# Feed-forward tail: later landing of the last bounced block for the second position tile, with the matching silu buffer, split order and down-projection waits

A Trainium2 kernel in raw Bass, reviewed for correctness before it was run.

## The reference

~~~python
import math
import jax, jax.numpy as jnp
from jax import lax
import numpy as np
D_MODEL = 1024
BATCH = 1
SEQ = 256
DEPTH = 2
N_A_LAYERS = DEPTH // 2
N_B_LAYERS = DEPTH - N_A_LAYERS
DIFF_HEADS = 8
DIFF_SUB_DIM = D_MODEL // (2 * DIFF_HEADS)
DIFF_V_DIM = 2 * DIFF_SUB_DIM
SWA_Q_HEADS = 16
SWA_KV_HEADS = 2
SWA_HEAD_DIM = D_MODEL // SWA_Q_HEADS
SWA_GROUP = SWA_Q_HEADS // SWA_KV_HEADS
SWA_KV_WIDTH = SWA_KV_HEADS * SWA_HEAD_DIM
WINDOW = 128
BLOCK = 128
D_FF = 2816
ROPE_THETA = 500000.0
ROT_DIM = SWA_HEAD_DIM // 4
NORM_EPS = 1e-5
kernel_name = "yoco_diffattn_swa_sink_macaron"
def rms_norm(x, g):
    xf = x.astype(jnp.float32)
    y = xf * lax.rsqrt(jnp.mean(xf * xf, axis=-1, keepdims=True) + NORM_EPS)
    return (y * g.astype(jnp.float32)).astype(x.dtype)
def rope_tables(positions):
    inv_freq = ROPE_THETA ** (-jnp.arange(0, ROT_DIM, 2, dtype=jnp.float32) / ROT_DIM)
    ang = positions.astype(jnp.float32)[..., None] * inv_freq
    return jnp.cos(ang), jnp.sin(ang)
def apply_partial_rope(x, cos, sin):
    half = cos.shape[-1]
    rot = 2 * half
    bshape = cos.shape[:2] + (1,) * (x.ndim - 3) + (half,)
    c = cos.reshape(bshape).astype(x.dtype)
    s = sin.reshape(bshape).astype(x.dtype)
    x1 = x[..., :half]
    x2 = x[..., half:rot]
    return jnp.concatenate([x1 * c - x2 * s, x2 * c + x1 * s, x[..., rot:]], axis=-1)
def swiglu(x, w_gate, w_up, w_down):
    return (jax.nn.silu(x @ w_gate) * (x @ w_up)) @ w_down
def diff_attention(u, w_qkv, w_o, lq1, lk1, lq2, lk2, g_sub, cos, sin, lambda_init):
    B, S, _ = u.shape
    nblk = S // BLOCK
    qkv = u @ w_qkv
    q, k, v = jnp.split(qkv, [D_MODEL, 2 * D_MODEL], axis=-1)
    q = apply_partial_rope(q.reshape(B, S, DIFF_HEADS, 2, DIFF_SUB_DIM), cos, sin)
    k = apply_partial_rope(k.reshape(B, S, DIFF_HEADS, 2, DIFF_SUB_DIM), cos, sin)
    v = v.reshape(B, S, DIFF_HEADS, DIFF_V_DIM)
    f32 = jnp.float32
    lam = (jnp.exp(jnp.sum(lq1.astype(f32) * lk1.astype(f32)))
           - jnp.exp(jnp.sum(lq2.astype(f32) * lk2.astype(f32))) + lambda_init)
    scale = DIFF_SUB_DIM ** -0.5
    q_blocks = q.reshape(B, nblk, BLOCK, DIFF_HEADS, 2, DIFF_SUB_DIM).transpose(1, 0, 2, 3, 4, 5)
    key_idx = jnp.arange(S)
    def one_block(args):
        q_blk, blk = args
        s = jnp.einsum('bqhcd,bkhcd->bhcqk', q_blk, k).astype(f32) * scale
        q_idx = blk * BLOCK + jnp.arange(BLOCK)
        causal = key_idx[None, :] <= q_idx[:, None]
        p = jax.nn.softmax(jnp.where(causal, s, -jnp.inf), axis=-1)
        a = p[:, :, 0] - lam * p[:, :, 1]
        return jnp.einsum('bhqk,bkhe->bqhe', a.astype(v.dtype), v)
    o = lax.map(one_block, (q_blocks, jnp.arange(nblk)))
    o = o.transpose(1, 0, 2, 3, 4).reshape(B, S, DIFF_HEADS, DIFF_V_DIM)
    o = rms_norm(o, g_sub) * (1.0 - lambda_init)
    return o.reshape(B, S, D_MODEL) @ w_o
def banded(t):
    B, S = t.shape[:2]
    tb = t.reshape(B, S // BLOCK, BLOCK, SWA_KV_HEADS, SWA_HEAD_DIM)
    prev = jnp.concatenate([jnp.zeros_like(tb[:, :1]), tb[:, :-1]], axis=1)
    return jnp.concatenate([prev, tb], axis=2)
def shared_kv(h, g_kv, w_k, b_k, w_v, b_v, cos, sin):
    B, S, _ = h.shape
    u = rms_norm(h, g_kv)
    k = apply_partial_rope((u @ w_k + b_k).reshape(B, S, SWA_KV_HEADS, SWA_HEAD_DIM), cos, sin)
    v = (u @ w_v + b_v).reshape(B, S, SWA_KV_HEADS, SWA_HEAD_DIM)
    return banded(k), banded(v)
def band_mask(nblk):
    i = jnp.arange(BLOCK)[:, None]
    j = jnp.arange(2 * BLOCK)[None, :]
    dist = i + BLOCK - j
    in_win = (dist >= 0) & (dist < WINDOW)
    has_prev = (jnp.arange(nblk) > 0)[:, None, None]
    return in_win[None] & (has_prev | (j >= BLOCK)[None])
def swa_sink_attention(u, w_q, b_q, sinks, w_o, b_o, k_band, v_band, cos, sin):
    B, S, _ = u.shape
    nblk = S // BLOCK
    q = apply_partial_rope((u @ w_q + b_q).reshape(B, S, SWA_Q_HEADS, SWA_HEAD_DIM), cos, sin)
    q = q.reshape(B, nblk, BLOCK, SWA_KV_HEADS, SWA_GROUP, SWA_HEAD_DIM)
    f32 = jnp.float32
    s = jnp.einsum('bnqhgd,bnkhd->bnhgqk', q, k_band).astype(f32) * (SWA_HEAD_DIM ** -0.5)
    mask = band_mask(nblk)[None, :, None, None]
    s = jnp.where(mask, s, -jnp.inf)
    sink = sinks.astype(f32).reshape(1, 1, SWA_KV_HEADS, SWA_GROUP, 1, 1)
    m = jnp.maximum(jnp.max(s, axis=-1, keepdims=True), sink)
    p = jnp.exp(s - m)
    p = p / (jnp.sum(p, axis=-1, keepdims=True) + jnp.exp(sink - m))
    o = jnp.einsum('bnhgqk,bnkhd->bnqhgd', p.astype(v_band.dtype), v_band)
    return o.reshape(B, S, D_MODEL) @ w_o + b_o
def setup_inputs(seed: int = 0) -> dict:
    key = jax.random.key(seed)
    ks = iter(jax.random.split(key, 40))
    f32 = jnp.float32
    def dense(shape, fan_in):
        return jax.random.normal(next(ks), shape, f32) * (fan_in ** -0.5)
    def gain(shape):
        return 1.0 + 0.02 * jax.random.normal(next(ks), shape, f32)
    def small(shape, s):
        return s * jax.random.normal(next(ks), shape, f32)
    x = jax.random.normal(next(ks), (BATCH, SEQ, D_MODEL), f32)
    offsets = jax.random.randint(next(ks), (BATCH, 1), 0, 4096, dtype=jnp.int32)
    positions = jnp.arange(SEQ, dtype=jnp.int32)[None, :] + offsets
    return {
        "x": x,
        "positions": positions,
        "ln_ffn1": gain((DEPTH, D_MODEL)),
        "ffn1_w_gate": dense((DEPTH, D_MODEL, D_FF), D_MODEL),
        "ffn1_w_up": dense((DEPTH, D_MODEL, D_FF), D_MODEL),
        "ffn1_w_down": dense((DEPTH, D_FF, D_MODEL), D_FF),
        "ln_mix": gain((DEPTH, D_MODEL)),
        "ln_ffn2": gain((DEPTH, D_MODEL)),
        "ffn2_w_gate": dense((DEPTH, D_MODEL, D_FF), D_MODEL),
        "ffn2_w_up": dense((DEPTH, D_MODEL, D_FF), D_MODEL),
        "ffn2_w_down": dense((DEPTH, D_FF, D_MODEL), D_FF),
        "a_w_qkv": dense((N_A_LAYERS, D_MODEL, 3 * D_MODEL), D_MODEL),
        "a_w_o": dense((N_A_LAYERS, D_MODEL, D_MODEL), D_MODEL),
        "a_lambda_q1": small((N_A_LAYERS, DIFF_SUB_DIM), 0.1),
        "a_lambda_k1": small((N_A_LAYERS, DIFF_SUB_DIM), 0.1),
        "a_lambda_q2": small((N_A_LAYERS, DIFF_SUB_DIM), 0.1),
        "a_lambda_k2": small((N_A_LAYERS, DIFF_SUB_DIM), 0.1),
        "a_subln": gain((N_A_LAYERS, DIFF_V_DIM)),
        "b_w_q": dense((N_B_LAYERS, D_MODEL, D_MODEL), D_MODEL),
        "b_b_q": small((N_B_LAYERS, D_MODEL), 0.02),
        "b_sinks": small((N_B_LAYERS, SWA_Q_HEADS), 0.5),
        "b_w_o": dense((N_B_LAYERS, D_MODEL, D_MODEL), D_MODEL),
        "b_b_o": small((N_B_LAYERS, D_MODEL), 0.02),
        "kv_norm": gain((D_MODEL,)),
        "kv_w_k": dense((D_MODEL, SWA_KV_WIDTH), D_MODEL),
        "kv_b_k": small((SWA_KV_WIDTH,), 0.02),
        "kv_w_v": dense((D_MODEL, SWA_KV_WIDTH), D_MODEL),
        "kv_b_v": small((SWA_KV_WIDTH,), 0.02),
        "final_norm": gain((D_MODEL,)),
    }
def reference(x, positions, ln_ffn1, ffn1_w_gate, ffn1_w_up, ffn1_w_down, ln_mix, ln_ffn2,
              ffn2_w_gate, ffn2_w_up, ffn2_w_down, a_w_qkv, a_w_o, a_lambda_q1, a_lambda_k1,
              a_lambda_q2, a_lambda_k2, a_subln, b_w_q, b_b_q, b_sinks, b_w_o, b_b_o,
              kv_norm, kv_w_k, kv_b_k, kv_w_v, kv_b_v, final_norm):
    cos, sin = rope_tables(positions)
    h = x
    k_band = None
    v_band = None
    for layer in range(DEPTH):
        h = h + 0.5 * swiglu(rms_norm(h, ln_ffn1[layer]), ffn1_w_gate[layer],
                             ffn1_w_up[layer], ffn1_w_down[layer])
        u = rms_norm(h, ln_mix[layer])
        if layer < N_A_LAYERS:
            a = layer
            lambda_init = 0.8 - 0.6 * math.exp(-0.3 * layer)
            h = h + diff_attention(u, a_w_qkv[a], a_w_o[a], a_lambda_q1[a], a_lambda_k1[a],
                                   a_lambda_q2[a], a_lambda_k2[a], a_subln[a], cos, sin,
                                   lambda_init)
        else:
            b = layer - N_A_LAYERS
            h = h + swa_sink_attention(u, b_w_q[b], b_b_q[b], b_sinks[b], b_w_o[b], b_b_o[b],
                                       k_band, v_band, cos, sin)
        h = h + 0.5 * swiglu(rms_norm(h, ln_ffn2[layer]), ffn2_w_gate[layer],
                             ffn2_w_up[layer], ffn2_w_down[layer])
        if layer == N_A_LAYERS - 1:
            k_band, v_band = shared_kv(h, kv_norm, kv_w_k, kv_b_k, kv_w_v, kv_b_v, cos, sin)
    return rms_norm(h, final_norm)
_drawn_inputs = setup_inputs
def setup_inputs(seed=0):
    import zlib
    import numpy as np
    out = dict(_drawn_inputs(seed))
    spreads = {}
    factors = {'ln_ffn1': 4.238,
     'ln_ffn2': 6.343,
     'a_subln': 4.293,
     'b_b_q': 8.0,
     'b_sinks': 28.689,
     'b_b_o': 31.84,
     'kv_norm': 8.0,
     'kv_b_k': 59.708,
     'kv_b_v': 35.688,
     'final_norm': 7.506}
    for name, (base, spread) in spreads.items():
        noise = np.random.default_rng([zlib.crc32(name.encode()), seed]).standard_normal(out[name].shape)
        drawn = base * np.exp(spread * noise) if base else spread * noise
        out[name] = __import__('jax').numpy.asarray(drawn.astype(out[name].dtype))
    for name, factor in factors.items():
        out[name] = (out[name] * factor).astype(out[name].dtype)
    return out
~~~

## The kernel before

This version passed the check below.

Parts that the change does not touch are left out, as marked.

~~~python
import math
from contextlib import ExitStack
import numpy as np
import concourse.bass as bass
from concourse import mybir
F32 = mybir.dt.float32
F32R = mybir.dt.float32r
BF16 = mybir.dt.bfloat16
I32 = mybir.dt.int32
ALU = mybir.AluOpType
ACT = mybir.ActivationFunctionType
AX = mybir.AxisListType
P = 128
D = 1024
SEQ = 256
FF = 2816
KT = D // P
NPOS = SEQ // P
BANK = 512
UNIT = 2048
UNITS_HELD = 4
CH = 256
N_CHUNK = FF // CH
FT = FF // P
GU_UNITS = 2 * N_CHUNK
DN_UNITS = FT // 2
FFN_UNITS = GU_UNITS + DN_UNITS
H_BLOCKS = N_CHUNK // 2
H_READS = 4
HEADS = 8
HD = 64
ROT = 16
KVW = 128
EPS = 1e-5
THETA = 500000.0
LAMBDA_INIT = 0.8 - 0.6 * math.exp(-0.3 * 0)
SCALE = HD ** -0.5
MASKED = -3.0e38
U_FFN1_0 = 0
U_QKV = U_FFN1_0 + FFN_UNITS
U_WO_A = U_QKV + 12
U_FFN2_0 = U_WO_A + 4
U_KV = U_FFN2_0 + FFN_UNITS
U_FFN1_1 = U_KV + 1
U_WQ = U_FFN1_1 + FFN_UNITS
U_WO_B = U_WQ + 4
U_FFN2_1 = U_WO_B + 4
N_UNITS = U_FFN2_1 + FFN_UNITS
VECS = ["ln_ffn1_0", "ln_mix_0", "ln_ffn2_0", "kv_norm", "ln_ffn1_1", "ln_mix_1", "b_b_q",
        "b_b_o", "ln_ffn2_1", "final_norm"]
VEC_RING = 3
# ... lines 52 to 80 left out
def trunk(nc, a, out):
    with ExitStack() as ctx:
        def sb(name, shape, dt=F32):
            return ctx.enter_context(nc.sbuf_tensor(name, shape, dt))
        def sem(name):
            return ctx.enter_context(nc.semaphore(name))
# ... lines 87 to 91 left out
        with nc.sbuf_tensor("att_1", [P, FT * SEQ], F32) as att_1:
            pass
        hT_hi = sb("hT_hi", [P, FT, SEQ], F32R)
        with nc.sbuf_tensor("att_2", [P, FT * SEQ], F32) as att_2:
# ... lines 96 to 147 left out
        v_a = att_2[:, 0:2 * D].rearrange("p (t n) -> p t n", t=NPOS)
        turned = [silu[:, pos, :, :].rearrange("p j n -> p (j n)") for pos in range(NPOS)]
        bounce = nc.dram_tensor("h_bounce", (NPOS, P, BANK), F32).ap()
        landed = [xn[:, pos, 0:BANK] for pos in range(NPOS)]
# ... lines 152 to 154 left out
        kv_xn = [h[:, :, :].rearrange("p a n -> p (a n)"), att_1[:, 2 * KT * SEQ:2 * KT * SEQ + D]]
        probs = [silu[:, :, :, :].rearrange("p a b n -> p (a b n)"),
                 h[:, :, :].rearrange("p a n -> p (a n)")]
        bank = [ctx.enter_context(nc.psum_tensor(f"bank{b}", [P, BANK], F32)) for b in range(8)]
# ... lines 159 to 177 left out
        s_res = sem("s_res")
        s_silu = sem("s_silu")
        s_turned = [sem(f"s_turned{i}") for i in range(NPOS)]
        s_bounced = [sem(f"s_bounced{i}") for i in range(NPOS)]
        s_hT = [sem(f"s_hT{i}") for i in range(NPOS)]
        s_hT_lo = [sem(f"s_hT_lo{i}") for i in range(NPOS)]
        s_hipart = sem("s_hipart")
        s_ss = sem("s_ss")
# ... lines 186 to 215 left out
        ROUNDS = rounds(0) + rounds(1)
        NORMS = ["ln_ffn1_0", "ln_mix_0", "ln_ffn2_0", "kv_norm", "ln_ffn1_1", "ln_mix_1", "ln_ffn2_1",
                 "final_norm"]
        def xn_count(name, pos):
            if name in ("kv_norm", "ln_ffn1_1"):
                return NPOS * NORMS.index("kv_norm") + 2 * pos + (1 if name == "kv_norm" else 2)
            return NPOS * NORMS.index(name) + pos + 1
        def xn_of(name, pos):
            return kv_xn[pos] if name == "kv_norm" else xn[:, pos, :]
        def x_banks(name, pos):
            if name in ("kv_norm", "ln_ffn1_1"):
                return (4, 5) if name == "kv_norm" else (6, 7)
            return 4 + 2 * pos, 5 + 2 * pos
        def x_parts(name):
            return (hT_hi, hT_lo) if name == "kv_norm" else (xT_hi, xT_lo)
        def w_parts(u):
            if u == U_KV:
                return [f[:, KT:2 * KT, :].rearrange("p k s -> p (k s)") for f in (hT_hi, hT_lo)]
            return [f[:, slot(u), :] for f in (w_hi, w_lo)]
        def half_no(pos, j):
            return NPOS * pos + j + 1
        ROTATED = {"q_a": 0, "k_a": 2 * NPOS, "q_b": 4 * NPOS}
        def rotated(what, pos, j):
            return ROTATED[what] + half_no(pos, j)
        def qk_bank(which, pos, j):
            return acc(1, j) if (which, pos) == (1, 1) else 4 + 2 * (pos if which == 0 else 0) + j
        def o_bank(pos, j):
            return ((acc(0, 0), acc(1, 1)), (4, 6))[pos][j]
        def block_no(f, g):
            return H_BLOCKS * f + g + 1
        def vec_of(name):
            n = VECS.index(name)
            return n % VEC_RING, 16 * (n // VEC_RING + 1)
        filled = {}
        FILLED_PER_TURN = 2
        taken = {}
        def in_sbuf(eng, key):
            b, n = taken[key]
            eng.wait_ge(s_read[b], n)
        LOOP_TURNS = 3
        TABLES = 5
        def half_of(view, u, i):
            return view[:, u, :].rearrange("p (k g c) -> p k g c", k=4, g=2)[:, :, i, :]
        @block.tensor
        def _(pe):
            uses = [0] * 8
            count = [0]
            def take(b, turn=None):
                if turn is not None:
                    pe.wait_ge(s_read[b], turn + uses[b])
                elif uses[b]:
                    pe.wait_ge(s_read[b], uses[b])
                uses[b] += 1
            def fill(mm, key):
# ... lines 270 to 274 left out
            def unit_ready(u, turn=None):
                pe.wait_ge(s_lo, u + 1 if turn is None else turn * UNITS_HELD + (u + 1))
            def columns_pass(u, half, pos, j, key, turn=None):
                if pos == 0:
# ... lines 279 to 282 left out
                for k in range(4):
                    kt = 4 * half + k
                    cols = slice(BANK * k, BANK * (k + 1))
                    for i, (xs, ws) in enumerate(((xT_hi, w_hi), (xT_hi, w_lo), (xT_lo, w_hi))):
                        mm = nc.tensor.matmul(bank[b][:, :], xs[:, kt, own(pos)], ws[:, slot(u), cols],
                                              start=(kt == 0 and i == 0), stop=(kt == KT - 1 and i == 2))
                if pos == 1:
# ... lines 290 to 294 left out
            def last_rows_pass(u, kt0, key):
                for j in range(2):
                    for k in range(2):
                        kt = kt0 + k
                        cols = slice(D * k + BANK * j, D * k + BANK * (j + 1))
                        for i, (lhs, ws) in enumerate(((hT_hi, w_hi), (hT_hi, w_lo), (hT_lo, w_hi))):
                            mm = nc.tensor.matmul(bank[acc(1, j)][:, :], lhs[:, kt, own(1)], ws[:, slot(u), cols],
                                                  start=False, stop=(k == 1 and i == 2))
                    if j == 0:
# ... lines 304 to 306 left out
            def rows_pass(u, kt0, n_kt, pos, lhs_hi, lhs_lo, key):
# ... lines 308 to 312 left out
                for k in range(2):
                    kt = kt0 + k
                    for j in range(2):
                        cols = slice(D * k + BANK * j, D * k + BANK * (j + 1))
                        for i, ws in enumerate((w_hi, w_lo)):
                            nc.tensor.matmul(bank[acc(pos, j)][:, :], lhs_hi[:, kt, own(pos)],
                                             ws[:, slot(u), cols], start=(kt == 0 and i == 0), stop=False)
                    for j in range(2):
                        cols = slice(D * k + BANK * j, D * k + BANK * (j + 1))
                        mm = nc.tensor.matmul(bank[acc(pos, j)][:, :], lhs_lo[:, kt, own(pos)],
                                              w_hi[:, slot(u), cols], start=False, stop=(kt == n_kt - 1))
                if pos == 1:
# ... lines 325 to 330 left out
            def transposes(srcs, b, key, turn=None):
                take(b, turn)
                for i, src in enumerate(srcs):
                    mm = nc.tensor.transpose(bank[b][:, P * i:P * (i + 1)], src, ident[:, :])
                fill(mm, key)
                note(key, b)
            def tiles(view, j):
                return [view[:, BANK * j + P * i:BANK * j + P * (i + 1)] for i in range(4)]
            def x_transposes(name, pos):
                pe.wait_ge(s_xn, xn_count(name, pos))
                for j, b in enumerate(x_banks(name, pos)):
                    transposes(tiles(xn_of(name, pos), j), b, ("xT", name, pos, j))
            def x_ready(name, pos):
                for j in range(2):
                    in_sbuf(pe, ("xT", name, pos, j))
            def h_transposes(pos, f):
                b = acc(pos, 0)
                pe.wait_ge(s_read[b], uses[b])
                transposes([h[:, pos, P * i:P * (i + 1)] for i in range(2)], 4 + 2 * pos, ("hT", f, pos))
            def ffn(f, u0, name, next_name):
# ... lines 351 to 358 left out
                        x_transposes(name, 1)
                    columns_pass(u0 + 4 * g + 3, 1, 0, 1, ("gu", f, g, 1), turn)
                    if g == 0:
                        if name == "ln_ffn1_1":
                            kv_pass(1)
                        x_ready(name, 1)
                    gate_up(4 * g, 1, 0, g, turn)
                    gate_up(4 * g + 2, 1, 1, g, turn)
                    gate_up(4 * g + 4, 0, 0, g + 1, turn)
                x_ready(name, 0)
                gate_up(0, 0, 0, 0)
                turn_of(0)
                at = count[0], list(uses)
                with pe.Fori(0, LOOP_TURNS) as turn:
                    turn_of(1, turn)
                assert count[0] - at[0] == FILLED_PER_TURN
                count[0] += FILLED_PER_TURN * (LOOP_TURNS - 1)
                for b in range(8):
                    uses[b] += (uses[b] - at[1][b]) * (LOOP_TURNS - 1)
                turn_of(4)
                gate_up(20, 1, 0, 5)
                h_transposes(0, f)
                def down(ts, pos):
                    for i in ts:
                        if i == DN_UNITS - 1:
                            pe.wait_ge(s_read[4 + 2 * pos], h_read[pos])
                        rows_pass(u0 + GU_UNITS + i, 2 * i, FT, pos, hT_hi, hT_lo, ("down", f))
                h_read = [uses[4], uses[6] + 1]
                pe.wait_ge(s_hT_lo[0], block_no(f, H_BLOCKS - 1))
                down((0, 1), 0)
                h_transposes(1, f)
                down((2,), 0)
                pe.wait_ge(s_hT_lo[1], block_no(f, H_BLOCKS - 1))
                down((0, 1, 2), 1)
                down((3, 4, 5, 6), 0)
                down((3, 4, 5, 6), 1)
                down((7, 8, 9, 10), 0)
                down((7, 8, 9), 1)
                if next_name:
                    x_transposes(next_name, 0)
                    if next_name == "kv_norm":
                        x_transposes("ln_ffn1_1", 0)
                    down((10,), 1)
                else:
                    last_rows_pass(u0 + FFN_UNITS - 1, FT - 2, ("down", f))
            def kv_pass(pos):
                x_ready("kv_norm", pos)
                if pos == 0:
                    unit_ready(U_KV)
                take(acc(pos, 1))
                note(("kv", pos), acc(pos, 1))
                w, (hi, lo) = 2 * KVW, w_parts(U_KV)
                for kt in range(KT):
                    cols = slice(w * kt, w * (kt + 1))
                    for i, (xs, ws) in enumerate(((hT_hi, hi), (hT_hi, lo), (hT_lo, hi))):
                        mm = nc.tensor.matmul(bank[acc(pos, 1)][:, 0:w], xs[:, kt, own(pos)], ws[:, cols],
                                              start=(kt == 0 and i == 0), stop=(kt == KT - 1 and i == 2))
                if pos == 0:
# ... lines 417 to 419 left out
            def scores(layer, pos, r):
                if layer == 1 and pos == 1 and r == 2:
                    in_sbuf(pe, ("qT_b", 1, 1))
                n, keys = per_bank(pos), P * (pos + 1)
                mask = mask_a if layer == 0 else mask_b
                mask = mask[:, 1 - pos:2, :].rearrange("p b k -> p (b k)").unsqueeze(1).to_broadcast([P, n, keys])
                for b in pair(r):
                    take(b)
                    nc.tensor.matmul(bank[b][:, :].rearrange("p (n k) -> p n k", n=n), identb[:, :], mask,
                                     start=True, stop=False, skip_group_check=True)
                for i in range(n):
                    head = n * r + i
                    for c, b in enumerate(pair(r)):
                        rows = slice(HD * c, HD * (c + 1))
                        kT = kT_a[head // 4][rows, head % 4, 0:keys] if layer == 0 else kT_b[rows, head // 4, 0:keys]
                        mm = nc.tensor.matmul(bank[b][:, keys * i:keys * (i + 1)], qT[rows, head, own(pos)], kT,
                                              start=False, stop=(i == n - 1), skip_group_check=True)
                        if i == n - 1:
                            fill(mm, ("scores", layer, pos, r, c))
                            note(("scores", layer, pos, r, c), b)
            def p_transposes(layer, pos, r):
                n, nk = per_bank(pos), pos + 1
                if layer == 0:
                    pe.wait_ge(s_mix, round_no(pos, r) + 1)
                    transposes(tiles(a_mix[:, r % 2, :], 0), pair(r)[1], ("pT", 0, pos, r, 1))
                    return
                in_sbuf(pe, ("scores", 1, pos, r, 1))
                view = probs[r % 2].rearrange("p (i c k q) -> p i c k q", i=n, c=2, k=nk)
                for c, b in enumerate(pair(r)):
                    transposes([view[:, i, c, k, :] for i in range(n) for k in range(nk)], b,
                               ("pT", 1, pos, r, c))
            def values(layer, pos, r):
                n, nk = per_bank(pos), pos + 1
                for c in (1,) if layer == 0 else (0, 1):
                    in_sbuf(pe, ("pT", layer, pos, r, c))
                if layer == 0 and r % (rounds(pos) // 2) == 0:
                    in_sbuf(pe, ("qkv", 2, 2 * r // rounds(pos), pos))
                for i in range(n):
                    head = n * r + i
# ... lines 459 to 461 left out
                    for c in range(1 if layer == 0 else 2):
                        for k in range(nk):
                            if layer == 0:
                                lhsT = pT[:, r % 2, P * (nk * i + k):P * (nk * i + k + 1)]
                                v = v_a[:, k, KVW * head:KVW * (head + 1)]
                                o = bank[acc(pos, j)][:, KVW * (head % 4):KVW * (head % 4 + 1)]
                            else:
                                lhsT = pT[:, r % 2, BANK * c + P * (nk * i + k):BANK * c + P * (nk * i + k + 1)]
                                v = kvb[:, k, KVW + HD * j:KVW + HD * (j + 1)]
                                at = HD * (2 * (head % 4) + c)
                                o = bank[acc(pos, j)][:, at:at + HD]
                            mm = nc.tensor.matmul(o, lhsT, v, start=(k == 0), stop=(k == nk - 1))
                    if head % 4 == 3:
                        fill(mm, ("o", layer, pos, j))
                        note(("o", layer, pos, j), acc(pos, j))
            def o_transposes(layer, pos, j):
                if layer == 0:
                    pe.wait_ge(s_on, half_no(pos, j))
                else:
                    in_sbuf(pe, ("o", 1, pos, j))
                transposes(tiles(xn[:, pos, :], j), o_bank(pos, j), ("oT", layer, pos, j))
            def attend(layer, u_wo, next_name):
                def wo(i, pos):
                    if i % 2 == 0:
                        in_sbuf(pe, ("oT", layer, pos, i // 2))
                    rows_pass(u_wo + i, 2 * i, KT, pos, xT_hi, xT_lo, ("wo", layer))
                p_transposes(layer, 1, 0)
# ... lines 489 to 512 left out
            def q_transposes(pos, j, b):
                pe.wait_ge(s_rope, rotated("q_b", pos, j))
                transposes(tiles(xn[:, pos, :], j), b, ("qT_b", pos, j))
            def warm(n):
                for _ in range(n):
                    nc.tensor.transpose(bank[7][:, 0:P], ident[:, :], ident[:, :])
            pe.wait_ge(s_ident, 2)
            warm(28)
            x_transposes("ln_ffn1_0", 0)
            warm(12)
            ffn(0, U_FFN1_0, "ln_ffn1_0", "ln_mix_0")
            def qk_transposes(which, pos):
                for j in range(2):
                    pe.wait_ge(s_rope, rotated(("q_a", "k_a")[which], pos, j))
                    transposes(tiles((q_a, k_a)[which][:, pos, :], j), qk_bank(which, pos, j),
                               ("qkT", which, pos, j))
# ... lines 529 to 533 left out
            for part in range(3):
                u0 = U_QKV + 4 * part
                for pos in range(NPOS):
                    for i in range(4):
# ... lines 538 to 550 left out
                        if (pos, i) == (0, 1):
                            pe.wait_ge(s_mask, 4)
                            qk_ready(0)
                            scores(0, 0, 0)
# ... lines 555 to 572 left out
            for pos in range(NPOS):
                for i in range(4):
                    if pos == 0 and i == 2:
                        pe.wait_ge(s_kdup, 2)
                        transposes([kdup[:, t, g, :, :].rearrange("p e d -> p (e d)")
                                    for g in range(2) for t in range(NPOS)], 4, ("kT",))
# ... lines 579 to 605 left out
        def _(sp):
# ... lines 607 to 613 left out
            def h_out(f, pos, g):
                sp.wait_ge(s_turned[pos], block_no(f, g))
                sp.dma_start(bounce[pos], turned[pos]).then_inc(s_bounced[pos], 16)
            def h_in(f, pos, g):
                sp.wait_ge(s_bounced[pos], block_no(f, g) * 16)
                src = bounce[pos].rearrange("(a i) (q n) -> q i a n", a=4, q=H_READS)
                for q in range(H_READS):
# ... lines 621 to 669 left out
            def columns(u0, n_chunks, w):
                view = w.rearrange("(k p) n -> p k n", p=P)
                for c in range(n_chunks):
                    for half in range(2):
                        u = u0 + 2 * c + half
                        dst = raw[:, slot(u), :].rearrange("p (k n) -> p k n", k=4)
                        load(u, [(dst[:, 2 * i:2 * i + 2, :],
                                  view[:, 4 * half + 2 * i:4 * half + 2 * i + 2, BANK * c:BANK * (c + 1)])
                                 for i in range(2)])
            def vector(name):
                src = {"ln_ffn1_0": a["ln_ffn1"][0:1], "ln_mix_0": a["ln_mix"][0:1],
                       "ln_ffn2_0": a["ln_ffn2"][0:1], "kv_norm": a["kv_norm"].unsqueeze(0),
# ... lines 682 to 719 left out
        def _(pool):
# ... lines 721 to 763 left out
            NEAREST = 1.5 * 2.0 ** 23
# ... lines 765 to 771 left out
            PI = 3.1415925
# ... lines 773 to 862 left out
        def _(act):
# ... lines 864 to 877 left out
            def square(pos, key=None):
                if key is None:
                    act.wait_ge(s_x[pos], 16)
                else:
                    in_sbuf(act, (*key, pos, 1))
                junk_free()
                t.next("ss")
                nc.scalar.activation(junk[:, :], x[:, pos, :], ACT.Square,
                                     accum_out=ss[:, pos:pos + 1]).then_inc(s_ss, 1)
            def hi_part(dst, b, key, n_tiles=4, turn=None):
                act.wait_ge(s_filled, filled[key] if turn is None else turn * FILLED_PER_TURN + filled[key])
                src = bank[b][:, 0:P * n_tiles].rearrange("p (k s) -> p k s", k=n_tiles)
                nc.scalar.activation(dst, src, ACT.Copy).then_inc(s_hipart, 1)
            def x_hi(name, pos):
                for j, b in enumerate(x_banks(name, pos)):
                    hi_part(x_parts(name)[0][:, 4 * j:4 * j + 4, own(pos)], b, ("xT", name, pos, j))
            def ffn(f, u0, name, aside=None):
                def silu_gate(pos, j, g, turn=None):
                    if pos == 0:
                        n = filled["gu", f, g, j]
                        act.wait_ge(s_filled, n if turn is None else turn * FILLED_PER_TURN + n)
                    else:
                        n = u0 + 4 * g + 2 * j + 2
                        act.wait_ge(s_used, n if turn is None else turn * UNITS_HELD + n)
                    nc.scalar.activation(silu[:, pos, j, :], bank[acc(pos, j)][:, 0:CH], ACT.Silu).then_inc(s_silu, 1)
                def h_hi(pos, g, turn=0):
                    act.wait_ge(s_hT[pos], (block_no(f, g) + turn) * 16 * H_READS)
                    nc.scalar.activation(hT_hi[:, bass.ds((g + turn) * 4, 4), own(pos)].rearrange("p t (q s) -> p t q s", q=4),
                                         landed[pos].rearrange("p (q t s) -> p t q s", q=4, t=4),
                                         ACT.Copy).then_inc(s_hipart, 1)
                def h_last_hi(pos):
                    hi_part(hT_hi[:, FT - 2:FT, own(pos)], 4 + 2 * pos, ("hT", f, pos), 2)
                def turn_of(g, turn=None):
                    if g == 0:
                        if name == "ln_ffn1_1":
                            x_hi("kv_norm", 1)
                        x_hi(name, 1)
                    silu_gate(0, 1, g, turn)
                    split(u0 + 4 * g + 4, turn)
                    split(u0 + 4 * g + 5, turn)
                    if g:
                        h_hi(1, g - 1, 0 if turn is None else turn)
                    silu_gate(1, 0, g, turn)
                    split(u0 + 4 * g + 6, turn)
                    split(u0 + 4 * g + 7, turn)
                    silu_gate(1, 1, g, turn)
                    h_hi(0, g, 0 if turn is None else turn)
                    silu_gate(0, 0, g + 1, turn)
                silu_gate(0, 0, 0)
                turn_of(0)
                if aside:
                    aside()
                with act.Fori(0, LOOP_TURNS) as turn:
                    turn_of(1, turn)
                turn_of(4)
                split(u0 + 24)
                split(u0 + 25)
                h_hi(1, 4)
                silu_gate(1, 0, 5)
                h_last_hi(0)
                h_last_hi(1)
                for i in range(26, 33):
                    split(u0 + i)
            def boundary(key, u0, name):
                square(0, key)
                split(u0)
                split(u0 + 1)
                x_hi(name, 0)
                split(u0 + 2)
                split(u0 + 3)
                square(1, key)
            def copy_bank(dst, b, sem_full, n):
                act.wait_ge(sem_full, n)
                return nc.scalar.activation(dst, bank[b][:, :], ACT.Copy)
            def transposed(dst, b, key):
                copy_bank(dst, b, s_filled, filled[key]).then_inc(s_read[b], 1)
            def exps(layer, pos, r):
                act.wait_ge(s_negm, ROUNDS * layer + round_no(pos, r) + 1)
                n, keys = per_bank(pos), P * (pos + 1)
                p = probs[r % 2].rearrange("p (i c k) -> p i c k", i=n, c=2)
                for c, b in enumerate(pair(r)):
                    for i in range(n):
                        head = n * r + i
                        ins = nc.scalar.activation(p[:, i, c, :], bank[b][:, keys * i:keys * (i + 1)], ACT.Exp,
                                                   bias=negm[:, pos, head, c:c + 1], scale=SCALE,
                                                   accum_out=den[:, pos, head, c:c + 1])
# ... lines 964 to 1117 left out
            for j in range(2):
                cols = slice(BANK * j, BANK * (j + 1))
                act.wait_ge(s_res, j + 1)
                nc.scalar.activation(junk[:, cols], x[:, 1, cols], ACT.Square,
                                     accum_out=ss_part[:, j:j + 1]).then_inc(s_ss, 1)
        @block.vector
        def _(dve):
            t = Tally()
# ... lines 1126 to 1128 left out
            def split(u, turn=None):
# ... lines 1130 to 1132 left out
                hi, lo = w_parts(u)
                nc.vector.tensor_tensor(lo, raw[:, slot(u), :], hi.bitcast(F32), ALU.subtract).then_inc(s_lo, 1)
            def lo_part(dst, hi, b, n_tiles=4):
                dve.wait_ge(s_hipart, t.next("hipart"))
                src = bank[b][:, 0:P * n_tiles].rearrange("p (k s) -> p k s", k=n_tiles)
                nc.vector.tensor_tensor(dst, src, hi.bitcast(F32), ALU.subtract).then_inc(s_read[b], 1)
            def x_lo(name, pos):
                hi, lo = x_parts(name)
                for j, b in enumerate(x_banks(name, pos)):
                    lo_part(lo[:, 4 * j:4 * j + 4, own(pos)], hi[:, 4 * j:4 * j + 4, own(pos)], b)
            def norm(name, pos, fresh=True):
# ... lines 1144 to 1146 left out
                dve.wait_ge(s_vec[v], n)
                nc.vector.scalar_tensor_tensor(out=xn_of(name, pos), in0=x[:, pos, :], scalar=rstd[:, pos:pos + 1],
                                               in1=vec[:, v, :], op0=ALU.mult, op1=ALU.mult).then_inc(s_xn, 1)
            def residual(key, pos, scale, u_last):
                if pos == 0:
                    dve.wait_ge(s_filled, filled[key])
                else:
                    dve.wait_ge(s_used, u_last + 1)
                for j in range(2):
                    cols = slice(BANK * j, BANK * (j + 1))
                    nc.vector.scalar_tensor_tensor(out=x[:, pos, cols], in0=bank[acc(pos, j)][:, :], scalar=scale,
                                                   in1=x[:, pos, cols], op0=ALU.mult,
                                                   op1=ALU.add).then_inc(s_read[acc(pos, j)], 1)
            def boundary(key, u_last, u0, name, scale=0.5):
                residual(key, 0, scale, u_last)
                norm(name, 0)
                split(u0)
                split(u0 + 1)
                x_lo(name, 0)
                residual(key, 1, scale, u_last)
                split(u0 + 2)
                split(u0 + 3)
                norm(name, 1)
            def add_bias(dst, b, w, bias):
                nc.vector.tensor_tensor(dst, bank[b][:, 0:w], bias, ALU.add).then_inc(s_read[b], 1)
            def ffn(f, u0, name):
                def mul(pos, j):
                    dve.wait_ge(s_silu, t.next("silu"))
                    b = acc(pos, j)
                    nc.vector.tensor_tensor(h[:, pos, CH * j:CH * (j + 1)], silu[:, pos, j, :], bank[b][:, CH:2 * CH],
                                            ALU.mult).then_inc(s_read[b], 1)
                def h_turned(pos, g, turn=0):
                    b, n = taken["gu", f, g, 1, pos]
                    dve.wait_ge(s_read[b], n + turn)
                    nc.vector.transpose(turned[pos].rearrange("p (q t s) -> p t q s", q=4, t=4),
                                        h[:, pos, :].rearrange("p (t q s) -> p t q s", t=4, q=4)
                                        ).then_inc(s_turned[pos], 1)
                def h_lo(pos, g, turn=0):
                    dve.wait_ge(s_hipart, t.next("hipart"))
                    tile = bass.ds((g + turn) * 4, 4)
                    nc.vector.tensor_tensor(hT_lo[:, tile, own(pos)].rearrange("p t (q s) -> p t q s", q=4),
                                            landed[pos].rearrange("p (q t s) -> p t q s", q=4, t=4),
                                            hT_hi[:, tile, own(pos)].rearrange("p t (q s) -> p t q s", q=4).bitcast(F32),
                                            ALU.subtract).then_inc(s_hT_lo[pos], 1)
                def h_last_lo(pos):
                    lo_part(hT_lo[:, FT - 2:FT, own(pos)], hT_hi[:, FT - 2:FT, own(pos)], 4 + 2 * pos, 2)
                def turn_of(g, turn=None):
                    if g == 0:
                        if name == "ln_ffn1_1":
                            x_lo("kv_norm", 1)
                        x_lo(name, 1)
                    mul(0, 1)
                    if g == 0 and name == "ln_ffn1_1":
                        dve.wait_ge(s_filled, filled["kv",])
                        add_bias(kvb[:, 1, :], acc(1, 1), 2 * KVW, bkv[:, :])
                    h_turned(0, g, 0 if turn is None else turn)
                    split(u0 + 4 * g + 4, turn)
                    split(u0 + 4 * g + 5, turn)
                    if g:
                        h_lo(1, g - 1, 0 if turn is None else turn)
                    mul(1, 0)
                    split(u0 + 4 * g + 6, turn)
                    split(u0 + 4 * g + 7, turn)
                    mul(1, 1)
                    h_turned(1, g, 0 if turn is None else turn)
                    h_lo(0, g, 0 if turn is None else turn)
                    mul(0, 0)
                mul(0, 0)
                turn_of(0)
                with dve.Fori(0, LOOP_TURNS) as turn:
                    t.enter(turn, {"silu": 4, "hipart": 2})
                    turn_of(1, turn)
                t.leave(LOOP_TURNS)
                turn_of(4)
                split(u0 + 24)
                split(u0 + 25)
                h_lo(1, 4)
                mul(1, 0)
                h_last_lo(0)
                h_last_lo(1)
                for i in range(26, 33):
                    split(u0 + i)
            def maxima(layer, pos, r):
                n, keys = per_bank(pos), P * (pos + 1)
                heads = slice(n * r, n * (r + 1))
                for c, b in enumerate(pair(r)):
                    dve.wait_ge(s_filled, filled["scores", layer, pos, r, c])
                    nc.vector.tensor_reduce(mx[:, pos, heads, c], bank[b][:, :].rearrange("p (i k) -> p i k", i=n),
                                            AX.X, ALU.max).then_inc(s_dve, 1)
                    t.next("dve")
                dve.wait_ge(s_dve, t.last("dve"))
                if layer == 0:
                    ins = nc.vector.tensor_scalar(negm[:, pos, heads, :], mx[:, pos, heads, :], -SCALE, None, ALU.mult)
                else:
                    sink = negsink[:, :].rearrange("p (h c) -> p h c", c=2)
                    ins = nc.vector.scalar_tensor_tensor(out=negm[:, pos, heads, :], in0=mx[:, pos, heads, :],
                                                         scalar=-SCALE, in1=sink[:, heads, :],
                                                         op0=ALU.mult, op1=ALU.min)
                ins.then_inc(s_negm, 1)
            def combine(pos, r):
                n, keys = per_bank(pos), P * (pos + 1)
                heads = slice(n * r, n * (r + 1))
                in_sbuf(dve, ("scores", 0, pos, r, 1))
                link(nc.vector.reciprocal(rden[:, pos, heads, :], den[:, pos, heads, :]))
                link(nc.vector.scalar_tensor_tensor(out=coef[:, pos, heads], in0=den[:, pos, heads, 0],
                                                    scalar=neglam[:, 0:1], in1=rden[:, pos, heads, 1],
                                                    op0=ALU.mult, op1=ALU.mult))
                p = probs[r % 2].rearrange("p (i c k) -> p i c k", i=n, c=2)
                for i in range(n):
                    head = n * r + i
                    ins = nc.vector.scalar_tensor_tensor(out=a_mix[:, r % 2, keys * i:keys * (i + 1)],
                                                         in0=p[:, i, 1, :], scalar=coef[:, pos, head:head + 1],
                                                         in1=p[:, i, 0, :], op0=ALU.mult, op1=ALU.add)
                ins.then_inc(s_mix, 1)
            def output(layer, pos, j):
                heads, b = slice(4 * j, 4 * j + 4), acc(pos, j)
                if layer == 1:
                    dve.wait_ge(s_esink, half_no(pos, j))
                    link(nc.vector.tensor_tensor(den[:, pos, heads, :], den[:, pos, heads, :],
                                                 sink_e[:, pos, heads, :], ALU.add))
                    link(nc.vector.reciprocal(rden[:, pos, heads, :], den[:, pos, heads, :]))
                dve.wait_ge(s_filled, filled["o", layer, pos, j])
                if layer == 0:
# ... lines 1270 to 1272 left out
                n = BANK // w
                nc.vector.tensor_tensor(
                    xn[:, pos, BANK * j:BANK * (j + 1)].rearrange("p (n d) -> p n d", n=n),
                    bank[b][:, :].rearrange("p (n d) -> p n d", n=n),
                    r.unsqueeze(2).to_broadcast([P, n, w]), ALU.mult).then_inc(s_read[b], 1)
            def sub_norm(pos, j):
                dve.wait_ge(s_orstd, half_no(pos, j))
                for head in range(4 * j, 4 * j + 4):
                    o = xn[:, pos, KVW * head:KVW * (head + 1)]
                    ins = nc.vector.scalar_tensor_tensor(out=o, in0=o, scalar=orstd[:, pos, head:head + 1],
                                                         in1=gsub[:, :], op0=ALU.mult, op1=ALU.mult)
                ins.then_inc(s_on, 1)
# ... lines 1285 to 1300 left out
            def split_half(u, i):
                dve.wait_ge((s_gate_hi, s_hi)[i], u + 1)
                ins = nc.vector.tensor_tensor(half_of(w_lo, u, i), half_of(raw, u, i),
                                              half_of(w_hi, u, i).bitcast(F32), ALU.subtract)
                if i == 1:
# ... lines 1306 to 1425 left out
_INS = ["x", "positions", "ln_ffn1", "ffn1_w_gate", "ffn1_w_up", "ffn1_w_down", "ln_mix", "ln_ffn2",
# ... lines 1427 to 1429 left out
def kernel(**inputs):
# ... lines 1431 to 1434 left out
    for name in _INS:
        arr = np.ascontiguousarray(inputs[name])
        arrays[f"in_{name}"] = arr
        args[name] = nc.dram_tensor(f"in_{name}", arr.shape, mybir.dt.from_np(arr.dtype), kind="ExternalInput").ap()
    out = nc.dram_tensor("out_h", (1, SEQ, D), F32, kind="ExternalOutput").ap()
# ... lines 1440 to 1443 left out
~~~

## The change

The last full block of h for position tile 1 goes through 32x32 transposes, a DRAM bounce and a re-read. The scalar and vector engines used to wait for that block before handling the final 256-column chunk. The change handles the last chunk and weight unit 26 first, and takes in block 4 of tile 1 afterwards. The tensor engine then starts the down projection of tile 1 on blocks 0 to 3 and waits for block 4 only at the unit that reads it. Since the block's DMA may still be reading `turned[1]`, the last silu of tile 1 is put into the free half of tile 0's silu buffer.

~~~diff
--- before.py
+++ after.py
@@ -240,8 +240,12 @@
         def qk_bank(which, pos, j):
             return acc(1, j) if (which, pos) == (1, 1) else 4 + 2 * (pos if which == 0 else 0) + j
         def o_bank(pos, j):
             return ((acc(0, 0), acc(1, 1)), (4, 6))[pos][j]
+        def silu_of(pos, j, g):
+            if (pos, g) == (1, N_CHUNK // 2):
+                return silu[:, 0, 1, :]
+            return silu[:, pos, j, :]
         def block_no(f, g):
             return H_BLOCKS * f + g + 1
         def vec_of(name):
             n = VECS.index(name)
@@ -379,17 +383,19 @@
                 gate_up(20, 1, 0, 5)
                 h_transposes(0, f)
                 def down(ts, pos):
                     for i in ts:
+                        if (pos, i) == (1, 2 * H_BLOCKS - 2):
+                            pe.wait_ge(s_hT_lo[1], block_no(f, H_BLOCKS - 1))
                         if i == DN_UNITS - 1:
                             pe.wait_ge(s_read[4 + 2 * pos], h_read[pos])
                         rows_pass(u0 + GU_UNITS + i, 2 * i, FT, pos, hT_hi, hT_lo, ("down", f))
                 h_read = [uses[4], uses[6] + 1]
                 pe.wait_ge(s_hT_lo[0], block_no(f, H_BLOCKS - 1))
                 down((0, 1), 0)
                 h_transposes(1, f)
                 down((2,), 0)
-                pe.wait_ge(s_hT_lo[1], block_no(f, H_BLOCKS - 1))
+                pe.wait_ge(s_hT_lo[1], block_no(f, H_BLOCKS - 2))
                 down((0, 1, 2), 1)
                 down((3, 4, 5, 6), 0)
                 down((3, 4, 5, 6), 1)
                 down((7, 8, 9, 10), 0)
@@ -898,9 +904,9 @@
                         act.wait_ge(s_filled, n if turn is None else turn * FILLED_PER_TURN + n)
                     else:
                         n = u0 + 4 * g + 2 * j + 2
                         act.wait_ge(s_used, n if turn is None else turn * UNITS_HELD + n)
-                    nc.scalar.activation(silu[:, pos, j, :], bank[acc(pos, j)][:, 0:CH], ACT.Silu).then_inc(s_silu, 1)
+                    nc.scalar.activation(silu_of(pos, j, g), bank[acc(pos, j)][:, 0:CH], ACT.Silu).then_inc(s_silu, 1)
                 def h_hi(pos, g, turn=0):
                     act.wait_ge(s_hT[pos], (block_no(f, g) + turn) * 16 * H_READS)
                     nc.scalar.activation(hT_hi[:, bass.ds((g + turn) * 4, 4), own(pos)].rearrange("p t (q s) -> p t q s", q=4),
                                          landed[pos].rearrange("p (q t s) -> p t q s", q=4, t=4),
@@ -931,13 +937,14 @@
                     turn_of(1, turn)
                 turn_of(4)
                 split(u0 + 24)
                 split(u0 + 25)
-                h_hi(1, 4)
                 silu_gate(1, 0, 5)
                 h_last_hi(0)
                 h_last_hi(1)
-                for i in range(26, 33):
+                split(u0 + 26)
+                h_hi(1, 4)
+                for i in range(27, 33):
                     split(u0 + i)
             def boundary(key, u0, name):
                 square(0, key)
                 split(u0)
@@ -1169,12 +1176,12 @@
                 norm(name, 1)
             def add_bias(dst, b, w, bias):
                 nc.vector.tensor_tensor(dst, bank[b][:, 0:w], bias, ALU.add).then_inc(s_read[b], 1)
             def ffn(f, u0, name):
-                def mul(pos, j):
+                def mul(pos, j, g=0):
                     dve.wait_ge(s_silu, t.next("silu"))
                     b = acc(pos, j)
-                    nc.vector.tensor_tensor(h[:, pos, CH * j:CH * (j + 1)], silu[:, pos, j, :], bank[b][:, CH:2 * CH],
+                    nc.vector.tensor_tensor(h[:, pos, CH * j:CH * (j + 1)], silu_of(pos, j, g), bank[b][:, CH:2 * CH],
                                             ALU.mult).then_inc(s_read[b], 1)
                 def h_turned(pos, g, turn=0):
                     b, n = taken["gu", f, g, 1, pos]
                     dve.wait_ge(s_read[b], n + turn)
@@ -1219,13 +1226,14 @@
                 t.leave(LOOP_TURNS)
                 turn_of(4)
                 split(u0 + 24)
                 split(u0 + 25)
-                h_lo(1, 4)
-                mul(1, 0)
+                mul(1, 0, 5)
                 h_last_lo(0)
                 h_last_lo(1)
-                for i in range(26, 33):
+                split(u0 + 26)
+                h_lo(1, 4)
+                for i in range(27, 33):
                     split(u0 + i)
             def maxima(layer, pos, r):
                 n, keys = per_bank(pos), P * (pos + 1)
                 heads = slice(n * r, n * (r + 1))
~~~

## The check

The check is the build for the chip, then a run in the instruction-level simulator with its race detector on. The run must end, and the outputs must be finite and agree with the reference within bounds. The ways it can end:

A. it passes
B. a data race: two accesses to the same memory (SBUF, PSUM or DRAM) that nothing orders, a PSUM bank conflict among them
C. a semaphore race: a wait that different increments can meet, or an increment or clear that is not ordered with a wait and can change what the wait sees
D. deadlock or hang: instructions wait on each other for ever, whether the build finds the cycle, the simulator stops, or the run times out
E. NaN or inf turns up in an output or on the way
F. wrong values: finite, but they differ from the reference by more than the check allows
G. a read of memory that was never written or still holds another tile's data, or an access out of bounds
H. the build refuses the kernel: no space, an operand or instruction that the hardware rules do not allow, or a check of the builder such as low-precision accumulation
I. the chip stops the program with an error

## The review, before the run

**Silu buffer.** `turned[1]` is `silu[:, 1, :, :]`, and `h_out(f, 1, 4)` may still read it when the last gate runs. `silu_of(1, 0, 5)` gives `silu[:, 0, 1, :]`, columns 256–511 of the row, which is disjoint from `turned[1]` at 512–1023.
- The previous tenants are gate (0,1,4), its `mul`, `h_turned(0, 4)` and the DMA out.
- ACT has already passed `h_hi(0, 4)`, whose wait on `s_hT[0]` follows `s_bounced[0]` and `s_turned[0]`, so all of them are finished.
- Gate (0,0,5) uses `silu[:, 0, 0, :]`, so the two do not meet.
- Writer and reader agree: `silu_gate(1, 0, 5)` and `mul(1, 0, 5)`. No other pos-1 call has g = 5, and the loop body is traced with g = 1.
- Later writers of silu come after the PE wait on `s_read[acc(1, 0)]` in `h_transposes(1, f)`. Safe.

**Counting semaphores.** ACT now raises `s_hipart` for last(0), last(1), then block 4. DVE takes `t.next("hipart")` in the same order: `h_last_lo(0)`, `h_last_lo(1)`, `h_lo(1, 4)`. The totals per FFN and the loop increments `{"silu": 4, "hipart": 2}` are unchanged. `s_silu` order is unchanged.

**Down-projection waits.** Block 4 is hT tiles 16–19. Unit i reads tiles 2i and 2i+1, so i = 8 is its first reader, and `2 * H_BLOCKS - 2` is 8. The first wait now asks for 5f+4, which covers blocks 0–3, tiles 0–15, i ≤ 7. The second asks for 5f+5, before i = 8 in `down((7, 8, 9), 1)`. Tiles 20–21 keep the `h_read[1]` wait on bank 6, except in the last feed-forward, where `last_rows_pass` reads them after the `s_lo` wait of the last unit, which follows `h_last_lo(1)` on DVE. No early read.

**Deadlock.** `split(u0 + 26)` reuses the slot of unit 22, so PE must finish unit 22 on both position tiles.
- PE gets there with h_lo(0,4), `mul(1, 0, 5)`, splits up to 24 and h_lo(1,3), all ahead of split 26. It no longer needs block 4 there; the old wait with the new order would have locked.
- Unit 27 needs h_hi(1,4), which needs only the bounce DMAs. The old order already required those before split 26, so SP cannot be holding them behind a later load.
- Unit 27's `s_lo` also follows `h_lo(1, 4)` on DVE, so PE's wait at i = 8 is already met.

**Other reuse.** `landed[1]` is next rewritten by the norm of position tile 1, after the residual step has waited for the last down unit. `kv_xn[1]` aliases hT_hi tiles 16–19 and is also written after that. `bounce[1]` is next written in the following FFN, after h_lo(1,4).

**Least trusted place.** `mul(1, 0, 5)` writes `h[:, 1, 0:256]`, which `h_turned(1, 4)` reads on the same engine.
- Before, gate (1,0,5) came after h_hi(1,4) on ACT, so the write was ordered after the transpose through `s_turned[1]`, the DMAs and `s_silu`. That chain is gone.
- The waits of `mul(0, 0)` and splits 24 and 25 do not visibly carry the transpose's completion. `s_used` at unit 21 and PE's bank waits reach only back to `mul(1, 0)` and `mul(0, 0)` of g = 4.
- What remains is DVE program order, with h_lo(0,4), `mul(0, 0)` and two splits in between. The Trainium skill's VectorE page says the next operation does not start until the pipe is empty, but that one that is not held starts earlier. Its measured failure is read-after-write, while this is write-after-read.
- The data are therefore right on an in-order engine. A detector that demands a semaphore even here would report it, unless the SP order, which is not shown, supplies one.

**Numerics and build.** Arithmetic, dtypes and shapes are unchanged, and `silu_of` returns the same [128, 256] view shape. No allocation is added.

Chances: A 0.60, B 0.28, C 0.02, D 0.04, E 0.01, F 0.02, G 0.01, H 0.01, I 0.01.

Forecast: A.

## The result

The version failed with a data race.

~~~text
RaceCondition: Single-core race (core 0)
WRITE(h) without proper synchronization with prior op READ(h) which is DVE instruction #72, but this WRITE is only synchronized with DVE instructions through #71.
Prior Instruction I-6412 : DVE StreamTranspose wait:S[s_read3]>=5 out=[dt.float32@silu_set+512:[[1024, 128], [32, 4], [128, 4], [1, 32]]] in=[dt.float32@h_set+512:[[1024, 128], [1, 512]]]  update:S[s_turned1]++1
Current Instruction I-6422 : DVE TensorTensor wait:S[s_silu]>=22 out=[dt.float32@h_set+512:[[1024, 128], [1, 256]]] in=[dt.float32@silu_set+256:[[1024, 128], [1, 256]], dt.float32@bank2_set+256:[[512, 128], [1, 256]]] op=AluOpType.mult  update:S[s_read2]++1
~~~

## The repair

A later version passed the same check. Against the failing version:

~~~diff
--- before.py
+++ after.py
@@ -1221,18 +1221,19 @@
                 mul(0, 0)
                 turn_of(0)
                 with dve.Fori(0, LOOP_TURNS) as turn:
                     t.enter(turn, {"silu": 4, "hipart": 2})
                     turn_of(1, turn)
                 t.leave(LOOP_TURNS)
                 turn_of(4)
                 split(u0 + 24)
                 split(u0 + 25)
+                dve.wait_ge(s_turned[1], block_no(f, H_BLOCKS - 1))
                 mul(1, 0, 5)
                 h_last_lo(0)
                 h_last_lo(1)
                 split(u0 + 26)
                 h_lo(1, 4)
                 for i in range(27, 33):
                     split(u0 + i)
             def maxima(layer, pos, r):
                 n, keys = per_bank(pos), P * (pos + 1)
~~~

## Why

**Which instructions.** The message names the two sides exactly. The writer waits for `S[s_silu]>=22`, reads `silu_set+256` and `bank2_set+256`, and writes 256 columns at `h_set+512`. That is `mul(1, 0, 5)`.

The silu count agrees for the first feed-forward: one gate before the turns, 4 in `turn_of(0)`, 3 × 4 in the loop and 4 in `turn_of(4)` make 21, so this one is number 22. The prior read waits for `S[s_read3]>=5`, reads 512 columns at `h_set+512` and raises `s_turned1`. That is `h_turned(1, 4)`, the fifth block of position tile 1.

**The hazard.** The transpose reads `h[:, 1, :]`, and `mul(1, 0, 5)` overwrites `h[:, 1, 0:256]`. This is a write after a read, both on DVE.

**What ordered it before.** `h_turned(1, 4)` raises `s_turned[1]`. SP waits for that in `h_out`, and then come `s_bounced[1]`, `h_in`, `s_hT[1]` and `h_hi(1, 4)` on ACT. From there two edges led back to DVE:
- `h_lo(1, 4)` stood directly before `mul(1, 0)` on DVE and waited on `s_hipart`.
- `h_hi(1, 4)` stood before `silu_gate(1, 0, 5)` on ACT, so the wait on `s_silu` carried the order too.

The turns have the same shape: `turn_of` puts `h_lo(1, g - 1, ...)` (for `g` above 0) before `mul(1, 0)` and `h_lo(0, g, ...)` before `mul(0, 0)`. So `h_lo` was also the wait that protected the next write of `h`.

**What the change did.** It moved both `h_hi(1, 4)` and `h_lo(1, 4)` behind unit 26, and both edges went with them. Giving the silu a new home protected `turned[1]`, the output of the transpose, but nothing protected its input `h[:, 1, :]`.

Between `h_turned(1, 4)` and the write DVE issues `h_lo(0, 4)`, `mul(0, 0)` and two splits. The wait lines of `split` are left out, but by the message none of these instructions carries the transpose's completion. The gate behind silu 22 waits for `s_used` at `u0 + 22`, which leads back through PE to `mul(1, 0)` of g = 4, earlier than the transpose.

The detector's "only synchronized with DVE instructions through #71" fits this. `h_turned(1, 4)` is #72 and itself waits on `s_read[3]`, raised by the `mul(1, 1)` before it. That #71 is this `mul` is inferred; the message does not print it.

**The repair.** One line is added: `dve.wait_ge(s_turned[1], block_no(f, H_BLOCKS - 1))`. `H_BLOCKS` is 5, so the value is 5f + 5, and `s_turned[1]` rises once per block, five times per feed-forward. The wait passes only when the transpose of block 4 has completed.

It cannot block for ever: `h_turned(1, 4)` stands earlier in the same DVE queue and waits on nothing after it. It is a real ordering edge, not a silencing of the check. It also does not wait for the DRAM bounce, so the reordering survives. The later version passed, and this is the only line in which it differs.

**Not settled.** The order of SP's loads lies in lines left out. The message shows only that no load carried this order back to DVE in time. Whether the overlap ever gave a wrong value is not shown.

## On a chip

Harm on a chip looks unlikely but is not run. By the Trainium skill's "VectorE: DVE Perf Modes" the wrong data measured on VectorE without a semaphore are stale reads after writes, and one intervening DVE operation removed them; here the hazard is a write after a read with four DVE operations between. The page does not measure this kind of pair, so program order is no proven substitute for the wait.

## The review in hindsight

The review named the cause. It picked out `mul(1, 0, 5)` writing `h[:, 1, 0:256]` against the read of `h_turned(1, 4)`, said that the chain was gone, gave B a chance of 0.28, and still forecast A.

The step that went wrong is the one from "The data are therefore right on an in-order engine" to a forecast of A. That sentence answers whether the values come out right. The check also runs a race detector, and the forecast rested without support on the detector counting DVE program order, or on SP's hidden order supplying an edge; the review itself named both as open. An edge not found among the printed lines should have weighed towards B.

The code gave some evidence. `h_turned` itself has `dve.wait_ge(s_read[b], n + turn)`, a DVE wait on a DVE `mul`, and `maxima` has `dve.wait_ge(s_dve, t.last("dve"))` for DVE's own reductions. Those are reads after writes, so they show that the kernel does not rely on DVE program order there, and do not settle the case of a write after a read.

The review also listed only the ACT path among the lost edges. The nearer one was on DVE: `h_lo(1, 4)` with its `s_hipart` wait stood directly before `mul(1, 0)`, as its counterpart does in `turn_of`.

The rest of the checks (silu columns, `s_hipart` order, down-projection waits, slot reuse) fit the repair's pass.

## What to carry to other kernels

When an instruction with a wait is moved later, list every buffer that the wait protected, not only the data it consumes: here `h_lo` also ordered the next write of `h` after the transpose's read. When a buffer is rehoused because an operation may still be in flight, check that operation's input as well as its output. The run shows that this race detector did not accept DVE's program order for this write after a read, so find the semaphore edge or wait on the reader's own increment.
